# A change to a kernel

A Trainium2 kernel in raw Bass for eight cores. Each change is traced through the code before it is run; then its result is given, and at the end why.

## The inputs

From the reference program:

~~~python
D_MODEL = 1024
BATCH = 8
SEQ = 2048
DEPTH = 4
N_MIXERS = 2
CONV_WIDTH = 3
ML_HEADS = 4
ML_V_DIM = D_MODEL // ML_HEADS
ML_QK_DIM = ML_V_DIM // 2
ML_QK_W = ML_HEADS * ML_QK_DIM
ML_V_W = ML_HEADS * ML_V_DIM
ML_IN_W = 2 * ML_QK_W + 2 * ML_V_W + 2 * ML_HEADS
ML_CHUNK = 64
GATE_SOFTCAP = 15.0
D_FF = ((8 * D_MODEL // 3 + 127) // 128) * 128
EPS = 1e-6
kernel_name = "hybrid_shortconv_mlstm_convffn_adaln"
def setup_inputs(seed: int = 0) -> dict:
    key = jax.random.key(seed)
    ks = jax.random.split(key, 24)
    n_sc = (DEPTH + 1) // 2
    n_ml = DEPTH // 2
    d = D_MODEL
    f32 = jnp.float32
    nrm = lambda k, shape, s: jax.random.normal(k, shape, f32) * s
    return {
        "x": nrm(ks[0], (BATCH, SEQ, d), 1.0),
        "c": nrm(ks[1], (BATCH, d), 1.0),
        "ada_w": nrm(ks[2], (DEPTH, d, 6 * d), 0.2 * d ** -0.5),
        "ada_b": nrm(ks[3], (DEPTH, 6 * d), 0.02),
        "norm_mix_g": 1.0 + nrm(ks[4], (DEPTH, d), 0.05),
        "norm_ffn_g": 1.0 + nrm(ks[5], (DEPTH, d), 0.05),
        "sc_w_in": nrm(ks[6], (n_sc, d, 3 * d), d ** -0.5),
        "sc_conv_w": nrm(ks[7], (n_sc, CONV_WIDTH, d), CONV_WIDTH ** -0.5),
        "sc_w_out": nrm(ks[8], (n_sc, d, d), d ** -0.5),
        "ml_w_in": nrm(ks[9], (n_ml, d, ML_IN_W), d ** -0.5),
        "ml_b_i": nrm(ks[10], (n_ml, ML_HEADS), 0.1),
        "ml_b_f": jnp.linspace(3.0, 6.0, ML_HEADS, dtype=f32)[None, :] + nrm(ks[11], (n_ml, ML_HEADS), 0.1),
        "ml_norm_g": 1.0 + nrm(ks[12], (n_ml, ML_V_W), 0.05),
        "ml_w_out": nrm(ks[13], (n_ml, ML_V_W, d), ML_V_W ** -0.5),
        "ffn_w_up": nrm(ks[14], (DEPTH, d, 2 * D_FF), d ** -0.5),
        "ffn_conv_w": nrm(ks[15], (DEPTH, CONV_WIDTH, 2 * D_FF), CONV_WIDTH ** -0.5),
        "ffn_conv_b": nrm(ks[16], (DEPTH, 2 * D_FF), 0.02),
        "ffn_w_down": nrm(ks[17], (DEPTH, D_FF, d), D_FF ** -0.5),
        "final_norm_g": 1.0 + nrm(ks[18], (d,), 0.05),
    }
~~~

## The kernel

This version passes the check below. Parts that the changes do not touch are left out, as marked.

~~~python
import numpy as np
from contextlib import ExitStack
import concourse.bass as bass
import concourse.mybir as mybir
from concourse.bass_utils import run_bass_kernel_spmd
F32 = mybir.dt.float32
BF16 = mybir.dt.bfloat16
AF = mybir.ActivationFunctionType
ALU = mybir.AluOpType
DT_SIZE = {F32: 4, BF16: 2}
D = 1024
T = 2048
DEPTH = 4
DFF = 2816
NUP = 2 * DFF // 128
NCH = 8
HALF = 1024
TT = 512
# ... lines 19 to 23 left out
W_BYTES = 71680
ML_IN = 3080
PL = 320
P_ADAB, P_NMG, P_NFG, P_MIX, P_FCW, P_FCB = 0, 48, 56, 64, 136, 268
P_C = DEPTH * PL
P_FNG = P_C + 8
NP_COLS = P_FNG + 8
# ... lines 31 to 36 left out
def ap_ranges(ap):
# ... lines 38 to 51 left out
    if n_outer > 256:
        hi = sum((c - 1) * abs(s) for s, c in free) + 1
# ... lines 54 to 64 left out
class Sched:
# ... lines 66 to 119 left out
    def op(self, eng, fn, reads=(), writes=(), mark=True, dma=None, extra_deps=()):
# ... lines 121 to 149 left out
        for k, v in deps.items():
# ... lines 151 to 159 left out
            waits.append((k, v))
        self.ops[eng].append((waits, fn, tok if (mark or dma is not None) else None))
        self.nops += 1
        return tok
    def wait_only(self, eng, toks):
        waits = []
        for k, v in toks:
            if self.seen[eng].get(k, 0) < v:
                self.seen[eng][k] = v
                waits.append((k, v))
        self.ops[eng].append((waits, None, None))
    def act(self, out, in_, func, **kw):
        reads = [in_] + [v for k, v in kw.items() if _isap(v) and k != "accum_out"]
        writes = [out] + ([kw["accum_out"]] if "accum_out" in kw else [])
        return self.op("act", lambda e: e.activation(out=out, in_=in_, func=func, **kw), reads, writes)
    def tt(self, out, in0, in1, op):
        return self.op("dve", lambda e: e.tensor_tensor(out=out, in0=in0, in1=in1, op=op), [in0, in1], [out])
    def tt_pool(self, out, in0, in1, op):
        return self.op("pool", lambda e: e.tensor_tensor(out=out, in0=in0, in1=in1, op=op), [in0, in1], [out])
    def copy_pool(self, out, in_):
        return self.op("pool", lambda e: e.tensor_copy(out=out, in_=in_), [in_], [out])
    def stt(self, out, in0, scalar, in1, op0, op1):
        reads = [in0, in1] + ([scalar] if _isap(scalar) else [])
        return self.op("dve", lambda e: e.scalar_tensor_tensor(out=out, in0=in0, scalar=scalar, in1=in1, op0=op0, op1=op1),
                       reads, [out])
    def ts(self, out, in0, s1, s2, op0, op1=None):
        reads = [in0] + [s for s in (s1, s2) if _isap(s)]
        if op1 is None:
            return self.op("dve", lambda e: e.tensor_scalar(out=out, in0=in0, scalar1=s1, scalar2=None, op0=op0), reads, [out])
        return self.op("dve", lambda e: e.tensor_scalar(out=out, in0=in0, scalar1=s1, scalar2=s2, op0=op0, op1=op1), reads, [out])
# ... lines 190 to 201 left out
    def mm(self, out, lhsT, rhs, start, stop, mark):
        return self.op("pe", lambda e: e.matmul(out, lhsT=lhsT, rhs=rhs, start=start, stop=stop),
                       [lhsT, rhs], [out], mark=mark)
    def group(self, out, lhs_list, rhs_list):
        n = len(lhs_list)
        for k in range(n):
            self.mm(out, lhs_list[k], rhs_list[k], k == 0, k == n - 1, k == n - 1)
    def transpose(self, out, in_, ident):
        return self.op("pe", lambda e: e.transpose(out, in_, ident), [in_, ident], [out])
    def dma(self, eng, out, in_, sem, writes=None, after=()):
        w = writes if writes is not None else ([] if _is_dram(out) else [out])
        r = [] if _is_dram(in_) else [in_]
        return self.op(eng, lambda e: e.dma_start(out=out, in_=in_), r, w, dma=sem, extra_deps=after)
# ... lines 215 to 235 left out
def build_program(layer_ids, final_norm=True):
    nl = len(layer_ids)
# ... lines 238 to 240 left out
    dr = {}
    dr["xT"] = nc.dram_tensor("xT", [D, T], F32, kind="ExternalInput").ap()
    dr["params"] = nc.dram_tensor("params", [128, NP_COLS], F32, kind="ExternalInput").ap()
    dr["consts"] = nc.dram_tensor("consts", [128, 512], F32, kind="ExternalInput").ap()
    dr["ada_w"] = nc.dram_tensor("ada_w", [nl, D, 6 * D], F32, kind="ExternalInput").ap()
    dr["ada_t"] = nc.dram_tensor("ada_t", [nl, 6 * D, D], F32, kind="ExternalInput").ap()
    dr["c_rows"] = nc.dram_tensor("c_rows", [128, D], F32, kind="ExternalInput").ap()
    dr["ffn_w_up"] = nc.dram_tensor("ffn_w_up", [nl, D, 2 * DFF], F32, kind="ExternalInput").ap()
    dr["ffn_w_down"] = nc.dram_tensor("ffn_w_down", [nl, DFF, D], F32, kind="ExternalInput").ap()
    if sc_layers:
        dr["sc_w_in"] = nc.dram_tensor("sc_w_in", [len(sc_layers), D, 3 * D], F32, kind="ExternalInput").ap()
        dr["sc_w_out"] = nc.dram_tensor("sc_w_out", [len(sc_layers), D, D], F32, kind="ExternalInput").ap()
    if ml_layers:
        dr["ml_w_in"] = nc.dram_tensor("ml_w_in", [len(ml_layers), D, ML_IN], F32, kind="ExternalInput").ap()
        dr["ml_w_out"] = nc.dram_tensor("ml_w_out", [len(ml_layers), D, D], F32, kind="ExternalInput").ap()
    yT = nc.dram_tensor("yT", [D, T], F32, kind="ExternalOutput").ap()
    with ExitStack() as es:
        S = Sched(nc, es)
        def sb(name, shape, dt):
            return es.enter_context(nc.sbuf_tensor(name, shape, dt))
        x_sb = sb("x_sb", [128, NCH, T], F32)
        h_sb = sb("h_sb", [128, 2, NCH, HALF], BF16)
        work = sb("work", [128, W_BYTES // 2], BF16)
        ring = sb("ring", [128, NS, NCH, 512], BF16)
        params = sb("params_sb", [128, NP_COLS], F32)
        consts = sb("consts_sb", [128, 256], F32)
        ident_bf = sb("ident_bf", [128, 128], BF16)
        ones_bf = sb("ones_bf", [128, 128], BF16)
# ... lines 269 to 275 left out
        ps = es.enter_context(nc.psum_tensor("ps", [128, 8, 512], F32))
# ... lines 277 to 279 left out
        def view(t, boff, shape, dt):
            n = 1
            for s in shape:
                n *= s
            nb = n * DT_SIZE[dt]
            a = t[:, boff // 2:(boff + nb) // 2]
            if dt != BF16:
                a = a.bitcast(dt)
            if len(shape) == 1:
                return a
            names = " ".join("d%d" % i for i in range(len(shape)))
            kw = {"d%d" % i: shape[i] for i in range(len(shape) - 1)}
            return a.rearrange("p (%s) -> p %s" % (names, names), **kw)
# ... lines 293 to 304 left out
        actv = cv_([22, HALF], BF16)
# ... lines 306 to 308 left out
        rs_v = cv_([2, 512], F32)
# ... lines 310 to 317 left out
        yb_sc = cv_([NCH, HALF], BF16)
        cv_ = Carver(0)
        yb_ml = cv_([8, 8, 128], BF16)
# ... lines 321 to 345 left out
        ld_sem = [S.dma_sem("ld%d" % i) for i in range(4 * NCH)]
# ... lines 347 to 351 left out
        crow_sem = S.dma_sem("crow")
        S.dma("sp", params[:, :], dr["params"], misc_sem)
        S.dma("sp", consts[:, 0:128], dr["consts"][:, 128:256], misc2_sem)
        S.dma("sp", consts[:, 128:256], dr["consts"][:, 384:512], cst_sem[0])
        S.dma("pool", ident_bf[:, :], dr["consts"][:, 0:128], cst_sem[1])
        S.dma("pool", ones_bf[:, :], dr["consts"][:, 384:512], cst_sem[2])
        xTv = dr["xT"].rearrange("(c p) t -> p c t", p=128)
        gates = ((), [(ring_sem[0], 16)], [(ring_sem[2], 32)], [(ring_sem[2], 32)])
        for n in range(4):
            for c in range(NCH):
                hs = slice(n * TT, (n + 1) * TT)
                S.dma("sp", x_sb[:, c, hs], xTv[:, c, hs], ld_sem[NCH * n + c], after=gates[n])
        for h in range(HEADS):
# ... lines 365 to 371 stand in the diff
            i = state["issued"]
            src, kc, ncols = blocks[i]
            s = i % NS
            if kc < 0:
                dst = ring[:, s, :, :].rearrange("p k n -> p (k n)").rearrange("p (m k) -> p m k", m=4)
                S.dma("pool", dst, src, ring_sem[s], writes=[ring[:, s, :, :]])
            elif isinstance(src, tuple):
                for n, part in enumerate(src):
                    cs = slice(n * ncols, (n + 1) * ncols)
                    S.dma("pool", ring[:, s, 0:kc, cs], part, (ring_sem, ring2_sem)[n][s], writes=[ring[:, s, :, cs]])
            else:
                S.dma("pool", ring[:, s, 0:kc, 0:ncols], src, ring_sem[s], writes=[ring[:, s, :, :]])
            state["issued"] += 1
        def wblock(w_ap, r0, nrows, c0, ncols):
            src = w_ap[r0:r0 + nrows, c0:c0 + ncols].rearrange("(kc p) n -> p kc n", p=128)
            blocks.append((src, nrows // 128, ncols))
            return len(blocks) - 1
        def wblock_rows(w_ap, r0):
            src = w_ap[r0:r0 + 512, :].rearrange("(m p) k -> p m k", p=128)
            blocks.append((src, -1, 1024))
            return len(blocks) - 1
        def wblock_two(w_ap, c0s, n):
            src = tuple(w_ap[0:D, c0:c0 + n].rearrange("(kc p) n -> p kc n", p=128) for c0 in c0s)
            blocks.append((src, D // 128, n))
            return len(blocks) - 1
        def use_block(bi, hold=0):
            assert bi == state["consumed"], (bi, state["consumed"])
            while state["issued"] < min(len(blocks), bi + NS - hold):
                issue_next()
            state["consumed"] += 1
            return ring[:, bi % NS, :, :]
        def done_block(bi):
            while state["issued"] < min(len(blocks), bi + 1 + NS):
                issue_next()
# ... lines 406 to 417 left out
        def next_bank():
            b = min(BANKS, key=lambda p: bank_use[p])
            touch(b)
            return ps[:, b, :]
        def pcol(col):
            return params[:, col:col + 1]
        def wchunks(slot, m, nk=NCH):
            return [slot[:, k, m * 128:(m + 1) * 128] for k in range(nk)]
        def hcols(hf, sl):
            return [h_sb[:, hf, k, sl] for k in range(NCH)]
        def ada_parts(li):
            l = layer_ids[li]
            slot_l = l % 2
            pb = l * PL
            psa = ps[:, 4, 448:496]
            def reg(j, on_dve=False):
                if on_dve:
                    return wblock_rows(dr["ada_t"][li], j * 512)
                return wblock(dr["ada_w"][li], 0, D, j * 512, 512)
            def consume(j, bi):
                slot = use_block(bi)
                for m in range(4):
                    q = 4 * j + m
# ... lines 441 to 452 stand in the diff
                lo, hi = 4 * j, 4 * j + 4
                S.tt(mods[:, slot_l, lo:hi], src[:, lo:hi], params[:, pb + P_ADAB + lo:pb + P_ADAB + hi], ALU.add)
                a8 = mods[:, slot_l, hi - 8:hi]
                if j in (3, 9):
                    pg = P_NMG if j == 3 else P_NFG
                    S.stt(a8, a8, 1.0, params[:, pb + pg:pb + pg + 8], ALU.add, ALU.mult)
                if j in (5, 11):
                    S.ts(a8, a8, 1.0, None, ALU.add)
            return reg, consume, consume_dve
        ada0 = ada_parts(0)
        def ada_head():
# ... lines 464 to 475 stand in the diff
            S.act(rsv, rsv, AF.Exp, scale=-0.5)
        def apply_step(hf, t2, c, gm_ap, sh_ap, on_pool=False):
            tok = slice(hf * HALF + t2 * TT, hf * HALF + (t2 + 1) * TT)
            tn = tmpn_v[:, c % 2, :]
            S.stt(tn, x_sb[:, c, tok], gm_ap[:, c:c + 1], rs_v[:, t2, :], ALU.mult, ALU.mult)
            dst = h_sb[:, hf, c, t2 * TT:(t2 + 1) * TT]
            if on_pool:
                S.ts_pool(dst, tn, sh_ap[:, c:c + 1], 1.0, ALU.add, ALU.mult)
            else:
                S.act(dst, tn, AF.Identity, bias=sh_ap[:, c:c + 1], scale=1.0)
        def norm_direct(hf, t2, dst):
            tok = slice(hf * HALF + t2 * TT, hf * HALF + (t2 + 1) * TT)
            for c in range(NCH):
                S.act(dst(c), x_sb[:, c, tok], AF.Square)
# ... lines 490 to 495 stand in the diff
            tok = slice(hf * HALF + t2 * TT, hf * HALF + (t2 + 1) * TT)
            xs = x_sb[:, c, tok]
            S.stt(xs, xs, params[:, P_FNG + c:P_FNG + c + 1], rs_v[:, t2, :], ALU.mult, ALU.mult)
        yTv = yT.rearrange("(c p) t -> p c t", p=128)
        stores = []
        def store(c, lo, hi):
            stores.append(S.dma("sp", yTv[:, c, lo:hi], x_sb[:, c, lo:hi], st_sem))
        def final_sum(t2):
            pn = next_bank()
            S.group(pn, [ones_bf[:, :]] * NCH, [h_sb[:, 1, c, t2 * TT:(t2 + 1) * TT] for c in range(NCH)])
            rstd_from(pn, rs_v[:, t2, :])
        class Side:
            def __init__(self, hf, gm_ap=None, sh_ap=None, dve_sum=False, pool_add=False):
                self.a, self.b = [], []
                self.dve_sum = dve_sum
                for t2 in range(2):
                    for c in range(NCH):
# ... lines 513 to 522 left out
            def square(self, hf, t2, c):
# ... lines 524 to 526 left out
                else:
                    S.act(tmpn_v[:, c % 2, :], x_sb[:, c, tok], AF.Square)
                    add = S.tt if self.dve_sum else S.tt_pool
# ... lines 530 to 536 left out
            def tick_b(self):
                if self.a:
                    self.a.pop(0)()
                elif self.b:
                    self.b.pop(0)()
            def rest(self):
                while self.a or self.b:
                    self.tick_b()
        def xupdate(pb_ap, mc, hf, t2, gate_ap):
            tok = slice(hf * HALF + t2 * TT, hf * HALF + (t2 + 1) * TT)
            xs = x_sb[:, mc, tok]
            S.stt(xs, pb_ap, gate_ap[:, mc:mc + 1], xs, ALU.mult, ALU.add)
        def conv3(dst, src, w_cols):
            w0, w1, w2 = w_cols
            n = HALF
            S.ts(dst, src[:, 2:2 + n], w2, None, ALU.mult)
            S.stt(dst, src[:, 1:1 + n], w1, dst, ALU.mult, ALU.add)
            S.stt(dst, src[:, 0:n], w0, dst, ALU.mult, ALU.add)
        def halo_in(dst2, halo_ap, hf):
            if hf == 0:
# ... lines 557 to 564 stand in the diff
                    for m in range(4):
                        mc = 4 * cg + m
                        pb_ap = next_bank()
                        S.group(pb_ap, wchunks(slots[cg], m), [rhs_fn(k, t2) for k in range(NCH)])
                        xupdate(pb_ap, mc, hf, t2, gate)
# ... lines 570 to 578 stand in the diff
            pb = l * PL
            w_in = dr["sc_w_in"][j]
            seq = []
            first = li == 0 and hf == 0
            naj = [0]
            def with_ada(entry):
                aj = None
                if li == 0:
                    aj = ({2: 4, 4: 5} if hf == 0 else {0: 6, 1: 7, 2: 8, 3: 9}).get(naj[0])
                naj[0] += 1
                seq.append(entry + (aj, None if aj is None else ada0[0](aj)))
            for i in range(2):
                for a in range(2):
                    f0 = 4 * i + 2 * a
# ... lines 593 to 600 stand in the diff
                        side.tick_b()
                    elif li > 0 and (kind != "a" or ngrp[0] % 2 == 0):
                        side.tick_b()
                for kind, f0, bi, aj, abi in seq:
                    slot = use_block(bi)
                    if kind == "a" and first and f0 == 0:
                        halo_in(sc_pr[:, 0, 0:2], halo_pr[:, 0, :], hf)
                        halo_in(sc_pr[:, 1, 0:2], halo_pr[:, 1, :], hf)
# ... lines 609 to 617 stand in the diff
                                        o = 2 * part + n
                                        S.mm(pbs[n], slot[:, k, o * 128:(o + 1) * 128], h_sb[:, hf, k, hs], k == 0, k == NCH - 1, k == NCH - 1)
                                for m in range(2):
                                    if part == 0:
                                        S.act(sc_gc[:, m, hs], pbs[m], AF.Copy)
                                    else:
                                        S.tt(sc_pr[:, m, 2 + t2 * TT:2 + (t2 + 1) * TT], pbs[m], sc_gc[:, m, hs], ALU.mult)
                        for m in range(2):
                            conv3(sc_cv[:, m, :], sc_pr[:, m, :], [pcol(pb + P_MIX + jj * 8 + m) for jj in range(3)])
                            S.copy(halo_pr[:, m, :], sc_pr[:, m, 1024:1026])
                        ngrp[0] += 8
                    elif kind == "a":
                        for m2 in range(2):
# ... lines 631 to 633 left out
                            for t2 in range(2):
                                hs = slice(t2 * TT, (t2 + 1) * TT)
                                pb_ap = next_bank()
                                S.group(pb_ap, wchunks(slot, m2), hcols(hf, hs))
                                S.act(sc_gc[:, m, hs], pb_ap, AF.Copy)
                                tick("a")
                            for t2 in range(2):
                                pb_ap = next_bank()
                                S.group(pb_ap, wchunks(slot, 2 + m2), hcols(hf, slice(t2 * TT, (t2 + 1) * TT)))
                                S.tt(sc_pr[:, m, 2 + t2 * TT:2 + (t2 + 1) * TT], pb_ap, sc_gc[:, m, t2 * TT:(t2 + 1) * TT], ALU.mult)
                                tick("a")
                            conv3(sc_cv[:, m, :], sc_pr[:, m, :], [pcol(pb + P_MIX + jj * 8 + f) for jj in range(3)])
                            S.copy(halo_pr[:, f, :], sc_pr[:, m, 1024:1026])
                    else:
                        for m in range(4):
                            for t2 in range(2):
                                hs = slice(t2 * TT, (t2 + 1) * TT)
                                pb_ap = next_bank()
                                S.group(pb_ap, wchunks(slot, m), hcols(hf, hs))
                                S.tt(yb_sc[:, f0 + m, hs], pb_ap, sc_cv[:, m, hs], ALU.mult)
                                tick("b")
# ... lines 655 to 661 stand in the diff
            pb = l * PL
            w_up = dr["ffn_w_up"][li]
            w_dn = dr["ffn_w_down"][li]
            todo = []
            if li == 0 and hf == 0:
# ... lines 667 to 678 stand in the diff
                nblk[0] += 1
                extra = None
                if nblk[0] in spots and todo:
                    a, aj = todo.pop(0)
                    extra = (a, aj, a[0](aj, spots[nblk[0]]), spots[nblk[0]])
                seq.append((entry, extra))
            for i in range(6):
                ncols = 512 if i < 5 else 256
                with_ada(("v", i, ncols, wblock(w_up, 0, D, DFF + 512 * i, ncols)))
                with_ada(("g", i, ncols, wblock(w_up, 0, D, 512 * i, ncols)))
            nup = len(seq)
            tail = li + 1 == nl and hf == 1
# ... lines 691 to 712 left out
            def run():
# ... lines 714 to 716 left out
                if tail:
                    for i in range(2):
                        dst = h_sb[:, 0, 4 * i:4 * i + 4, :].rearrange("p c n -> p (c n)").rearrange("p (k n) -> p k n", k=8)
                        S.dma("pool", dst, w_dn[i * 1024:(i + 1) * 1024, 0:512].rearrange("(kc p) n -> p kc n", p=128), dn_sem[i])
# ... lines 721 to 735 left out
                for (kind, i, ncols, bi), extra in seq[:nup]:
                    slot = use_block(bi, hold=1 if ada_q else 0)
                    for m in range(ncols // 128):
# ... lines 739 to 743 left out
                        for t2 in range(2):
                            hs = slice(t2 * TT, (t2 + 1) * TT)
# ... lines 746 to 748 left out
                        if hf == 0:
                            S.act(acc, psf[:, o:o + 1024], AF.Identity, scale=w2, bias=bc)
                        else:
                            for e in range(2):
                                S.act(acc[:, e:e + 1], psf[:, o + e:o + e + 1], AF.Identity, scale=w2, bias=corr_u[:, q, e:e + 1])
                            S.act(acc[:, 2:1024], psf[:, o + 2:o + 1024], AF.Identity, scale=w2, bias=bc)
                        if hf == 0:
                            S.act(halo_u[:, :, q], psf[:, o + 1022:o + 1024], AF.Copy)
                        flush()
                        S.stt(acc[:, 1:1024], psf[:, o:o + 1023], w1, acc[:, 1:1024], ALU.mult, ALU.add)
                        S.stt(acc[:, 2:1024], psf[:, o:o + 1022], w0, acc[:, 2:1024], ALU.mult, ALU.add)
                        if kind == "g":
                            pend.append((acc, accv[:, m, :], jj))
                            if i > 0:
                                side.tick_a()
                    done_block(bi)
                    ada_step(extra)
                flush()
# ... lines 767 to 815 stand in the diff
                    for m in range(4):
                        mc = 4 * cg + m
                        for t2 in range(2):
                            hs = slice(t2 * TT, (t2 + 1) * TT)
                            pb_ap = next_bank()
                            S.group(pb_ap, wchunks(slot, m, nk), [actv[:, kb * 8 + k, hs] for k in range(nk)])
                            xupdate(pb_ap, mc, hf, t2, gate)
                            ada_tick()
                            if t2 == 1:
                                side.tick_b()
                    done_block(bi)
                    ada_step(extra)
                side.rest()
            return run
        def mlstm_phase(li, hf, md, side):
            l = layer_ids[li]
            j = ml_layers.index(l)
# ... lines 833 to 849 stand in the diff
                        S.memset(t, 0.0)
                    S.memset(sig[:, 0, :], 0.0)
                else:
                    S.copy(sig[:, 0, :], sig[:, 8, :])
                slot = use_block(b_g)
                pg = next_bank()[:, 0:64]
                for c8 in range(8):
                    S.group(pg[:, c8 * 8:(c8 + 1) * 8], hcols(hf, slice(c8 * 128, (c8 + 1) * 128)),
                            [slot[:, k, 0:8] for k in range(NCH)])
                done_block(b_g)
                S.tt(G1, pg, params[:, pb + P_MIX + 8:pb + P_MIX + 72], ALU.add)
                S.act(TH.rearrange("p c g -> p (c g)"), G1, AF.Tanh, scale=1.0 / 15.0)
                S.act(E4, TH[:, :, 4:8], AF.Exp, scale=-15.0)
                S.act(Lp, E4, AF.Ln, bias=one_col, scale=1.0)
                S.ts(IGt, TH[:, :, 0:4], 15.0, None, ALU.mult)
                def proj_dmajor(which, slot):
                    for m in range(HEADS):
                        for t2 in range(2):
                            hs = slice(t2 * TT, (t2 + 1) * TT)
                            pb_ap = next_bank()
                            S.group(pb_ap, wchunks(slot, m), hcols(hf, hs))
                            d_ = yb_ml[:, t2 * 4:(t2 + 1) * 4, (m if which == "q" else 4 + m), :]
                            src = pb_ap.rearrange("p (a b) -> p a b", a=4)
                            S.act(d_, src, AF.Copy, scale=(DK ** -0.5 if which == "q" else 1.0))
                            side.tick_b()
                            if which == "q":
# ... lines 876 to 883 stand in the diff
                S.mm(ps[:, 4, 64:96], tri_f, Lf, True, True, True)
                S.mm(ps[:, 4, 96:128], ones_f, Lf, True, True, True)
                S.ts(sig[:, 1:9, :], ptot, 0.5, None, ALU.mult)
                S.tt(X3[:, 0], pcum, sig[:, 1:9, :], ALU.subtract)
                S.tt(X3[:, 1], IGt, X3[:, 0], ALU.add)
                S.stt(X3[:, 2], sig[:, 1:9, :], -1.0, sig[:, 0:8, :], ALU.mult, ALU.subtract)
                S.act(EX.rearrange("p a c h -> p (a c h)"), X3.rearrange("p a c h -> p (a c h)"), AF.Exp)
                S.copy(exb, EX[:, 1])
# ... lines 892 to 898 stand in the diff
                pT = ps[:, 1, :].bitcast(BF16)
                pNum = ps[:, 2:4, :].rearrange("p b (h v) -> p (b h) v", h=2)
                pSm = ps[:, 4, :]
                pP = ps[:, 5, :].rearrange("p (h v) -> p h v", h=2)
                vb = [0]
                def cbf_step(c, h):
                    S.ts_pool(Cbf[:, h, :], C32[:, h, :], EX[:, 2, c, h:h + 1], 1.0, ALU.mult, ALU.mult)
                def nbf_step(c):
                    S.tt(nbf, n32, EX[:, 2, c, :], ALU.mult)
                def step_s(c):
                    for h in range(HEADS):
                        S.mm(pS[:, h, :], yb_ml[:, c, 4 + h, :], yb_ml[:, c, h, :], True, True, h == HEADS - 1)
                    S.tt(AT[:, c % 2], pS, tri4[:, :, :], ALU.mult)
                def step_k(c):
                    for h in range(HEADS):
                        S.transpose(pT[:, h * 128:(h + 1) * 128], yb_ml[:, c, 4 + h, :], ident_bf[:, :])
                    S.act(KT[:, c % 2].rearrange("p h d -> p (h d)"), pT[:, 0:512], AF.Copy)
                def step_v(c, i):
                    pb_ap = ps[:, 6 + vb[0] % 2, :]
# ... lines 918 to 945 left out
                def step_o(n):
                    t2, m = n // 8, n % 8
                    pb_ap = ps[:, 6 + vb[0] % 2, :]
# ... lines 949 to 953 left out
                def step_p(c, i):
                    for hh in range(2):
                        h = 2 * i + hh
                        S.mm(pP[:, hh, :], KT[:, c % 2, h, :], VS[:, c % 3, h, :], True, True, hh == 1)
                    if i == 1:
                        for h in range(HEADS):
                            S.mm(pSm[:, 4 + h:5 + h], KT[:, c % 2, h, :], exb[:, c, h:h + 1], True, True, h == HEADS - 1)
                    for hh in range(2):
                        h = 2 * i + hh
                        S.stt(C32[:, h, :], C32[:, h, :], EX[:, 2, c, h:h + 1], pP[:, hh, :], ALU.mult, ALU.add)
                        if c < 7:
                            cbf_step(c + 1, h)
                    if i == 1:
                        S.tt(n32, n32, EX[:, 2, c, :], ALU.mult)
                        S.tt(n32, n32, pSm[:, 4:8], ALU.add)
                        if c < 7:
                            nbf_step(c + 1)
# ... lines 971 to 983 left out
                def o_group():
                    step_o(n_o[0])
                    n_o[0] += 1
                for c in range(8):
                    if c < 7:
                        step_s(c + 1)
                        step_v(c + 1, 0)
                        if c == 6:
                            done_block(b_v[0])
                    else:
                        o_group()
# ... lines 995 to 1003 stand in the diff
                    if c < 7:
                        step_v(c + 1, 1)
# ... lines 1006 to 1012 stand in the diff
                    side.tick_b()
                for bi in b_o:
                    done_block(bi)
                for b in (5, 0, 1, 2, 3):
# ... lines 1017 to 1023 stand in the diff
        S.memset(eps_col[:, :], EPS)
        S.memset(one_col[:, :], 1.0)
        mhalf = sb("mhalf", [128, HEADS], F32)
        S.memset(mhalf[:, :], -0.5)
        mhalf = mhalf[:, :]
        eps_col = eps_col[:, :]
        one_col = one_col[:, :]
        def norm_cols(l, which):
            md = mods[:, l % 2, :]
            return (md[:, 8:16], md[:, 0:8]) if which == 1 else (md[:, 32:40], md[:, 24:32])
        sequence = [ada_head()]
        for li, l in enumerate(layer_ids):
            md = mods[:, l % 2, :]
            mixer = shortconv_phase if l % 2 == 0 else mlstm_phase
            ml = l % 2 == 1
            sequence.append(mixer(li, 0, md, Side(1, *norm_cols(l, 1), dve_sum=True, pool_add=ml)))
            sequence.append(mixer(li, 1, md, Side(0, *norm_cols(l, 2), dve_sum=True, pool_add=ml)))
            last = li + 1 == nl
            for hf in range(2):
                if hf == 0:
                    side = Side(1, *norm_cols(l, 2))
                elif not last:
                    side = Side(0, *norm_cols(layer_ids[li + 1], 1))
                else:
                    side = Side(0)
# ... lines 1049 to 1051 left out
        S.wait_only("sp", [stores[-1]])
# ... lines 1053 to 1132 left out
~~~

## The check

Each version is built for the chip and then run in the instruction-level simulator with its race detector on. The run must end, and the outputs must be finite and agree with the reference within bounds. A version can fail by a data race, a semaphore race, a deadlock, NaN or inf, wrong values, a read of memory that it has not written, or a refusal by the build. The simulator fills memory that was never written with NaN and refuses most reads of bytes that still belong to an earlier tile.

## Change 1, to the kernel above

~~~diff
--- before.py
+++ after.py
@@ -365,7 +365,6 @@
             S.copy(tri4[:, h, :], tri_f)
         S.act(condT[:, :], params[:, P_C:P_C + 8], AF.Silu)
         c_tmp = view(work, 45056, [D], F32)
-        S.dma("sp", c_tmp, dr["c_rows"], crow_sem)
         blocks = []
         state = {"issued": 0, "consumed": 0}
         def issue_next():
@@ -441,12 +440,12 @@
                     S.group(psa[:, q:q + 1], wchunks(slot, m), [condT[:, k:k + 1] for k in range(NCH)])
                 done_block(bi)
                 finish(j, psa)
-            def consume_dve(j, bi):
-                slot = use_block(bi).rearrange("p k n -> p (k n)").rearrange("p (m k) -> p m k", m=4)
+            def consume_dve(j, bi, guest=False):
+                slot = use_block(bi, hold=2 if guest else 0).rearrange("p k n -> p (k n)").rearrange("p (m k) -> p m k", m=4)
                 def one(m):
                     q = 4 * j + m
                     S.stt_acc(slot[:, m, :], slot[:, m, :], cond_b, mods[:, slot_l, q:q + 1])
-                    if m == 3:
+                    if m == 3 and not guest:
                         done_block(bi)
                 return [lambda m=m: one(m) for m in range(4)] + [lambda: finish(j, mods[:, slot_l, :])]
             def finish(j, src):
@@ -464,12 +463,14 @@
             bis = [ada0[0](j) for j in range(4)]
             def run():
                 norm_stats(0, 0)
+                pre_step(0)
                 for j, bi in enumerate(bis):
-                    if j == 3:
+                    if j == 2:
                         norm_stats(0, 1)
+                        pre_step(1)
                     ada0[1](j, bi)
-                for c in range(NCH):
-                    apply_step(0, 0, c, *norm_cols(layer_ids[0], 1))
+                for t2 in range(2):
+                    post_step(t2, *norm_cols(layer_ids[0], 1))
             return run
         def rstd_from(pn, rsv):
             S.act(rsv, pn, AF.Ln, scale=1.0 / D, bias=eps_col)
@@ -490,6 +491,18 @@
             pn = next_bank()
             S.group(pn, [ones_bf[:, :]] * NCH, [dst(c) for c in range(NCH)])
             rstd_from(pn, rs_v[:, t2, :])
+        xr_v = view(work, 26624, [NCH, HALF], F32)
+        def pre_step(t2):
+            for c in range(NCH):
+                S.tt(xr_v[:, c, t2 * TT:(t2 + 1) * TT], x_sb[:, c, t2 * TT:(t2 + 1) * TT], rs_v[:, t2, :], ALU.mult)
+        def post_step(t2, gm_ap, sh_ap):
+            for c in range(NCH):
+                dst = h_sb[:, 0, c, t2 * TT:(t2 + 1) * TT]
+                src = xr_v[:, c, t2 * TT:(t2 + 1) * TT]
+                if c % 3 == 2:
+                    S.act(dst, src, AF.Identity, scale=gm_ap[:, c:c + 1], bias=sh_ap[:, c:c + 1])
+                else:
+                    S.ts(dst, src, gm_ap[:, c:c + 1], sh_ap[:, c:c + 1], ALU.mult, ALU.add)
         def norm_stats(hf, t2):
             norm_direct(hf, t2, lambda c: h_sb[:, hf, c, t2 * TT:(t2 + 1) * TT])
         def final_step(hf, t2, c):
@@ -557,8 +570,14 @@
                 S.memset(dst2, 0.0)
             else:
                 S.copy(dst2, halo_ap)
-        def outproj(wo, hf, md, side, rhs_fn, hooks=()):
+        def guest_block(li, hf):
+            if not 1 <= li < nl - 1:
+                return None
+            a = ada_parts(li + 1)
+            return (a, hf, a[0](hf, True))
+        def outproj(wo, hf, md, side, rhs_fn, hooks=(), guest=None):
             gate = md[:, 16:24]
+            guest_q = []
             slots = [use_block(bi, hold=i) for i, bi in enumerate(wo)]
             for t2 in range(2):
                 for cg in range(2):
@@ -570,9 +589,18 @@
                         if t2 * 8 + mc < len(hooks) and hooks[t2 * 8 + mc]:
                             hooks[t2 * 8 + mc]()
                         side.tick_b()
+                        if guest and (t2, mc) == (1, 2):
+                            guest_q = guest[0][2](guest[1], guest[2], True)
+                        for _ in range(2):
+                            if guest_q:
+                                guest_q.pop(0)()
             side.rest()
+            for q_ in guest_q:
+                q_()
             for bi in wo:
                 done_block(bi)
+            if guest:
+                done_block(guest[2])
         def shortconv_phase(li, hf, md, side):
             l = layer_ids[li]
             j = sc_layers.index(l)
@@ -593,8 +621,11 @@
                     with_ada(("a", f0, wblock_two(w_in, (D + f0 * 128, 2 * D + f0 * 128), 256)))
                 with_ada(("b", 4 * i, wblock(w_in, 0, D, 512 * i, 512)))
             wo = [wblock(dr["sc_w_out"][j], 0, D, 512 * cg, 512) for cg in range(2)]
+            guest = guest_block(li, hf)
             def run():
                 ngrp = [0]
+                if li == 0 and hf == 1:
+                    S.dma("sp", c_tmp, dr["c_rows"], crow_sem)
                 def tick(kind):
                     ngrp[0] += 1
                     if li == 0 and (ngrp[0] > 27 if first else ngrp[0] > 14):
@@ -609,9 +640,6 @@
                         for part in range(2):
                             for t2 in range(2):
                                 hs = slice(t2 * TT, (t2 + 1) * TT)
-                                if part == 0 and t2 == 1:
-                                    for k in range(NCH):
-                                        apply_step(0, 1, k, *norm_cols(l, 1))
                                 pbs = [next_bank() for _ in range(2)]
                                 for k in range(NCH):
                                     for n in range(2):
@@ -655,7 +683,7 @@
                     done_block(bi)
                     if abi is not None:
                         ada0[1](aj, abi)
-                outproj(wo, hf, md, side, lambda k, t2: yb_sc[:, k, t2 * TT:(t2 + 1) * TT])
+                outproj(wo, hf, md, side, lambda k, t2: yb_sc[:, k, t2 * TT:(t2 + 1) * TT], guest=guest)
             return run
         def ffn_phase(li, hf, md, ada_li, side):
             l = layer_ids[li]
@@ -667,12 +695,11 @@
                 todo += [(ada0, 10), (ada0, 11)]
             if ada_li is not None:
                 ada = ada_parts(ada_li[0])
-                n0 = 4 if ada_li[1] == 6 and li == 0 else ada_li[1]
-                n1 = 4 if ada_li[1] == 0 and li == 0 else ada_li[1] + 6
-                if n1 == 12 and li == 0:
-                    n1 = 10
-                todo += [(ada, n) for n in range(n0, n1)]
-            spots = {4: False, 8: False, 13: True, 14: True, 15: True, 16: True}
+                if li == 0:
+                    todo += [(ada, n) for n in (range(0, 3) if hf == 0 else range(3, 8))]
+                else:
+                    todo += [(ada, n) for n in (range(2, 7) if hf == 0 else range(7, 12))]
+            spots = {4: False, 8: False, 13: True, 14: True, 16: True}
             seq = []
             nblk = [0]
             def with_ada(entry):
@@ -767,49 +794,53 @@
                 gate = md[:, 40:48]
                 if tail:
                     slots = early + [use_block(seq[nup + i][0][3], hold=i) for i in range(4)]
-                    for t2 in range(2):
-                        hs = slice(t2 * TT, (t2 + 1) * TT)
-                        def wt(mc, k):
-                            return slots[3 * (mc // 4) + k // 8][:, k % 8, (mc % 4) * 128:(mc % 4 + 1) * 128]
-                        if t2 == 0:
+                    tiles = ((0, 512), (512, 768), (768, 1024))
+                    def wt(mc, k):
+                        return slots[3 * (mc // 4) + k // 8][:, k % 8, (mc % 4) * 128:(mc % 4 + 1) * 128]
+                    def rs_of(lo, hi):
+                        return rs_v.rearrange("p t n -> p (t n)")[:, lo:hi]
+                    def tile_sum(lo, hi):
+                        pn = next_bank()[:, 0:hi - lo]
+                        S.group(pn, [ones_bf[:, :]] * NCH, [h_sb[:, 1, c, lo:hi] for c in range(NCH)])
+                        rstd_from(pn, rs_of(lo, hi))
+                    def tile_final(c, lo, hi):
+                        xs = x_sb[:, c, HALF + lo:HALF + hi]
+                        S.stt(xs, xs, params[:, P_FNG + c:P_FNG + c + 1], rs_of(lo, hi), ALU.mult, ALU.mult)
+                        store(c, HALF + lo, HALF + hi)
+                    for n, (lo, hi) in enumerate(tiles):
+                        if n == 0:
                             pbs = [next_bank() for _ in range(3)]
-                            for lo, hi in ((0, 18), (18, 22)):
+                            for k0, k1 in ((0, 18), (18, 22)):
                                 for mc in range(3):
-                                    for k in range(lo, hi):
-                                        S.mm(pbs[mc], wt(mc, k), actv[:, k, hs], k == 0, k == 21, k == 21)
+                                    for k in range(k0, k1):
+                                        S.mm(pbs[mc], wt(mc, k), actv[:, k, lo:hi], k == 0, k == 21, k == 21)
                         for mc in range(NCH):
-                            if t2 == 0 and mc < 3:
+                            if n == 0 and mc < 3:
                                 pb_ap = pbs[mc]
                             else:
-                                pb_ap = next_bank()
-                                S.group(pb_ap, [wt(mc, k) for k in range(22)], [actv[:, k, hs] for k in range(22)])
-                            xupdate(pb_ap, mc, hf, t2, gate)
-                            S.act(h_sb[:, 1, mc, hs], x_sb[:, mc, HALF + t2 * TT:HALF + (t2 + 1) * TT], AF.Square)
-                            if t2 == 0:
+                                pb_ap = next_bank()[:, 0:hi - lo]
+                                S.group(pb_ap, [wt(mc, k) for k in range(22)], [actv[:, k, lo:hi] for k in range(22)])
+                            xs = x_sb[:, mc, HALF + lo:HALF + hi]
+                            S.stt(xs, pb_ap, gate[:, mc:mc + 1], xs, ALU.mult, ALU.add)
+                            S.act(h_sb[:, 1, mc, lo:hi], xs, AF.Square)
+                            if n == 0:
                                 for _ in range(3):
                                     side.tick_b()
-                            else:
-                                if mc == 0:
-                                    side.rest()
+                            elif mc == 0:
+                                side.rest()
+                                if n == 1:
                                     for c in range(NCH):
                                         store(c, 0, HALF)
-                                    final_sum(0)
-                                else:
-                                    final_step(1, 0, mc - 1)
-                                    store(mc - 1, HALF, HALF + TT)
-                                if mc == 4:
-                                    S.act(x_sb[:, mc, HALF + TT:T], x_sb[:, mc, HALF + TT:T], AF.Copy, scale=pcol(P_FNG + mc))
-                    final_sum(1)
-                    final_step(1, 0, NCH - 1)
-                    store(NCH - 1, HALF, HALF + TT)
-                    for mc in (4, 0, 1, 2, 3, 5, 6, 7):
-                        if mc != 4:
-                            final_step(1, 1, mc)
-                        else:
-                            xs = x_sb[:, mc, HALF + TT:T]
-                            S.tt_pool(xs, xs, rs_v[:, 1, :], ALU.mult)
-                    for mc in (0, 1, 4, 2, 3, 5, 6, 7):
-                        store(mc, HALF + TT, T)
+                                tile_sum(*tiles[n - 1])
+                            else:
+                                tile_final(mc - 1, *tiles[n - 1])
+                        if n == 2:
+                            tile_final(NCH - 1, *tiles[1])
+                        elif n == 1:
+                            tile_final(NCH - 1, *tiles[0])
+                    tile_sum(*tiles[2])
+                    for c in range(NCH):
+                        tile_final(c, *tiles[2])
                     return
                 for di, ((cg, kb, nk, bi), extra) in enumerate(seq[nup:]):
                     slot = use_block(bi, hold=1 if ada_q else 0)
@@ -833,17 +864,17 @@
             pb = l * PL
             w_in = dr["ml_w_in"][j]
             b_g = wblock(w_in, 0, D, 3072, 8)
-            late = ada_parts(li) if li == 1 and hf == 1 else None
+            late = ada_parts(li) if li == 1 else None
             b_late = []
             b_q = wblock(w_in, 0, D, 0, 512)
-            if late:
-                b_late.append(late[0](10))
             b_k = wblock(w_in, 0, D, 512, 512)
             if late:
-                b_late.append(late[0](11))
+                for n in range(2):
+                    b_late.append(late[0](8 + 2 * hf + n))
             b_v = [wblock(w_in, 0, D, 1024 + 512 * i, 512) for i in range(2)]
             b_o = [wblock(w_in, 0, D, 2048 + 512 * i, 512) for i in range(2)]
             wo = [wblock(dr["ml_w_out"][j], 0, D, 512 * cg, 512) for cg in range(2)]
+            guest = guest_block(li, hf)
             def run():
                 if hf == 0:
                     for t in (C32, Cbf, n32, nbf):
@@ -876,8 +907,6 @@
                                 side.tick_b()
                 proj_dmajor("q", use_block(b_q))
                 done_block(b_q)
-                if late:
-                    late[1](10, b_late[0])
                 pcum = ps[:, 4, 64:96].rearrange("p (c h) -> p c h", c=8)
                 ptot = ps[:, 4, 96:128].rearrange("p (c h) -> p c h", c=8)
                 Lf = Lp.rearrange("p c h -> p (c h)")
@@ -892,7 +921,8 @@
                 proj_dmajor("k", use_block(b_k))
                 done_block(b_k)
                 if late:
-                    late[1](11, b_late[1])
+                    for n in range(2):
+                        late[1](8 + 2 * hf + n, b_late[n])
                 v_slot = [use_block(b_v[0]), use_block(b_v[1], hold=1)]
                 o_slot = [use_block(b_o[0], hold=2), use_block(b_o[1], hold=3)]
                 pS = ps[:, 0, :].rearrange("p (h t) -> p h t", h=HEADS)
@@ -995,9 +1025,12 @@
                         step_t(3)
                     step_num(c)
                     post_a(c)
-                    if c > 0:
+                    if 0 < c < 7:
                         o_group()
-                    step_p(c, 0)
+                    if c < 7 or hf == 0:
+                        step_p(c, 0)
+                    if c == 7:
+                        o_group()
                     if 4 <= c < 7:
                         step_t(c - 4)
                     post_b(c)
@@ -1006,7 +1039,8 @@
                         if c == 6:
                             done_block(b_v[1])
                         step_k(c + 1)
-                    step_p(c, 1)
+                    if c < 7 or hf == 0:
+                        step_p(c, 1)
                     post_c(c)
                     o_group()
                     side.tick_b()
@@ -1017,7 +1051,7 @@
                     touch(b)
                 hooks = [(lambda c=c: step_t(c, None)) for c in range(4, 8)]
                 hooks = [h_ for hk in hooks for h_ in (hk, None)]
-                outproj(wo, hf, md, side, lambda k, t2: yb_ml[:, t2 * 4:(t2 + 1) * 4, k, :], hooks)
+                outproj(wo, hf, md, side, lambda k, t2: yb_ml[:, t2 * 4:(t2 + 1) * 4, k, :], hooks, guest)
             return run
         eps_col = sb("eps_col", [128, 1], F32)
         one_col = sb("one_col", [128, 1], F32)
~~~

### Trace

1. Hunks in order.
 - Setup: the `c_tmp` DMA leaves the `sp` queue (`work` bytes 45056–49151, `crow_sem`).
 - `consume_dve` gains `guest`, with `hold=2` and no `done_block`.
 - `ada_head` uses `pre_step` and `post_step` through the new `xr_v`, 8×1024×4 = 32768 bytes at `work` 26624–59391.
 - `guest_block` and `outproj` add one adaLN row block (ring slot, `mods`).
 - `shortconv_phase`: `c_tmp` loads at li 0, hf 1; the mid-phase `apply_step` loop is removed.
 - `ffn_phase`: new `todo` ranges; `spots` loses 15.
 - Tail: tiles of 512, 256 and 256 columns (`rs_v`, PSUM, `x_sb`, `st_sem`).
 - `mlstm_phase`: late blocks 8–11; `step_p(7, ·)` skipped for hf 1; one `o_group` moved.

2. Who reads `c_tmp`, and could that be traced before the new load? The reader that makes `cond_b` is left out. In the passing code the load sat on `sp` behind x loads gated by `[(ring_sem[2], 32)]`. The second landing in slot 2 needs block 2 consumed by PE, after `norm_stats(0, 0)`, whose squares run on ACT. An ACT read of `c_tmp` traced at setup would have stood ahead of those squares and closed a cycle. So the read comes later, and `ada_head` and the printed shortconv code hold none. The first DVE use of `cond_b` is in the layer 0 ffn (spot 13), after shortconv hf 1. The new load precedes that.

3. Is the new load ordered with `xr_v`, which covers the same bytes? `S.dma` gives `c_tmp` as its write, and `S.tt`, `S.act` and `S.ts` give the `xr_v` slices as reads and writes to the same `op` bookkeeping. Both views come from `work`. The load is traced after every `post_step`, so it waits for those reads that share its bytes. Shortconv hf 1 leaves those bytes alone: the old load already had to survive both shortconv halves.

4. Head. For t2=0, `norm_stats` writes squares to `h_sb[:,0,c,0:512]` and the rstd to `rs_v[:,0,:]`; `pre_step(0)` multiplies fp32 by fp32 in SBUF. Blocks 0 and 1 are consumed, then t2=1 at j=2 needs x columns 512–1023, gated only on `ring_sem[0]` ≥ 16. Block 0 was issued at j=0, so this cannot wait on block 2. After j=3, `finish` has made `mods[:, 8:16]` the scale; 0:8 came from j 0 and 1. `post_step` then writes all of `h_sb[:,0]`; c = 2 and 5 go to ACT with `[P,1]` scale and bias, the others to DVE. Every half-0 column therefore exists before the shortconv, and the removed `apply_step` loop is covered.

5. Does `xr_v` lie on `rs_v` or `eps_col`? `eps_col` is its own tensor. `rs_v` is carved from `work` after `actv` (22×1024×2 = 45056 bytes) and three unseen lines. If it began below 59392, `pre_step` would overwrite the statistics. The deciding lines are left out, so this stays a residual risk. Later shortconv writes onto `xr_v` bytes are tracked accesses made after the reads.

6. The guest block. In layers li 1 and 2 the registration order is wo0, wo1, guest, and consumption is the same, so the assertion in `use_block` holds. With wo0 = b the guest is b+2, and `hold=2` issues only indices below b+NS. Slot b is not refilled while `wo` is in use. NS is at least 5, since four blocks are already held in the mLSTM and `hold=3` must still issue its block, so the guest block itself is issued. At (t2, mc) = (1, 2) five closures are queued; two pop at mc 2, two at mc 3, one at mc 4. `done_block` follows in order wo0, wo1, guest, after every reader is traced. No slot refill can pass an untraced read.

7. Is `cond_b` alive in a mixer? `c_tmp` is loaded once, and layers 1 and 2 already used `cond_b` in ffn after mixers had run in between. The destination `mods` slot is `(l+1)%2`, whose previous owner, layer l−1, has finished.

8. adaLN coverage.
 - Layer 1: ffn 0 hf 0 takes ada0 10 and 11, then 0–2 (five items, five spots); hf 1 takes 3–7; late takes 8, 9 in hf 0 and 10, 11 in hf 1.
 - Layers 2 and 3: guest takes 0 and 1, ffn takes 2–6 and 7–11.
 - All twelve are made once, in order, so the two-block adjustments in `finish` at 3, 5, 9 and 11 find their partner ready.

9. Deadlines. Layer 1's j=3 lands at spot 4 of ffn 0 hf 1. Could a side apply need it sooner? `tick_a` is left out, but `tick_b` empties `a` before `b`, and printed `tick_b` calls come in the down projection, blocks 13–18. If `tick_a` only serves `a`, the applies come after block 4; even a mixed list has 16 entries in `a` first, and only four ticks precede block 4's step. Columns 24:40 (j 6–9) are complete before mixer hf 1's side. Gate 40:48 is complete before ffn 1. The final row block, at spot 16, has two down blocks of eight ticks left for five closures.

10. mLSTM. Registration is g, q, k, late, late, v, v, o, o, and the late pair is consumed just after `done_block(b_k)`. PE writes bank 4 columns 448–495 while `pcum` and `ptot` lie in 64–127. The Trainium skill on PSUM says `first_mm` clears written bits and not data, and both regions come from completed groups, so the earlier values stay; they were also read before the k projection. Skipping `step_p(7, ·)` in hf 1 drops only updates of `C32` and `n32`, both cleared by `S.memset` at the next mLSTM layer's hf 0, if there is one. In hf 0 the update is kept for the carry. `o_group` runs once at c=0, twice at c=1–6 and three times at c=7: 1 + 12 + 3 = 16, as before.

11. Tail. At n=0 three banks accumulate 18 then 4 blocks with one start each; 512 columns fill one bank. At n=1, mc=0, `side.rest()` precedes `tile_sum(0, 512)`, so the side's use of `rs_v` is over in trace order. mc=1–7 finalise chunks 0–6 and the trailing call does chunk 7. n=2 does the same for 512–767, and the last loop covers 768–1023. All columns are scaled and stored once. Squares read `xs` before `tile_final` rewrites it. `rs_of` flattens contiguous bytes.

12. Stores: 8 + 24 = 32 on `st_sem`. Completion is not FIFO, as the Trainium skill on DMA states, so could the last wait pass early? `stores[-1]` carries the last counted value; if that is 32×16 = 512, all increments are needed. Every store reads a range that nothing later writes, so no intermediate value need be waited for.

13. Weighing: no fault follows from the printed lines. The riskiest new access is the `xr_v` write at 26624–59391. Its overlap with `c_tmp` is closed by the moved `S.dma("sp", c_tmp, dr["c_rows"], crow_sem)`; its distance from `rs_v` rests on unseen lines. Wrong values from that overlap are the main alternative. The forecast is a pass.

Verdict before the run: it passes the check (chance of passing: 83 in 100).

### Result

The version passed the check. It also gave the right result on a Trainium2 chip.

## Why change 1 passed

A near version deadlocked:

~~~text
DeadlockException: Deadlock detected!
simulate(): machine quiescent with 5 timeline(s) still parked — deadlock:
  Core 0: SP waits for PL, PL waits for PE, PE waits for DVE, DVE waits for SP.
  Core 0: SP is stuck at I-29482 (EventSemaphore, just before kernel.py:214): ring2 (Sem107) is 16 and must be >= 32. PL I-27107 (DMACopy, kernel.py:214) would add 16, but comes 6 instructions after I-27101, where PL is stuck; 62 more instructions would add to it.
[cut]
~~~

From that version to this one:

~~~diff
--- before.py
+++ after.py
@@ -366,5 +366,4 @@
         S.act(condT[:, :], params[:, P_C:P_C + 8], AF.Silu)
         c_tmp = view(work, 45056, [D], F32)
-        S.dma("sp", c_tmp, dr["c_rows"], crow_sem)
         blocks = []
         state = {"issued": 0, "consumed": 0}
@@ -442,10 +441,10 @@
                 done_block(bi)
                 finish(j, psa)
-            def consume_dve(j, bi):
-                slot = use_block(bi).rearrange("p k n -> p (k n)").rearrange("p (m k) -> p m k", m=4)
+            def consume_dve(j, bi, guest=False):
+                slot = use_block(bi, hold=2 if guest else 0).rearrange("p k n -> p (k n)").rearrange("p (m k) -> p m k", m=4)
                 def one(m):
                     q = 4 * j + m
                     S.stt_acc(slot[:, m, :], slot[:, m, :], cond_b, mods[:, slot_l, q:q + 1])
-                    if m == 3:
+                    if m == 3 and not guest:
                         done_block(bi)
                 return [lambda m=m: one(m) for m in range(4)] + [lambda: finish(j, mods[:, slot_l, :])]
@@ -592,5 +591,5 @@
                         side.tick_b()
                         if guest and (t2, mc) == (1, 2):
-                            guest_q = guest[0][2](guest[1], guest[2])
+                            guest_q = guest[0][2](guest[1], guest[2], True)
                         for _ in range(2):
                             if guest_q:
@@ -601,4 +600,6 @@
             for bi in wo:
                 done_block(bi)
+            if guest:
+                done_block(guest[2])
         def shortconv_phase(li, hf, md, side):
             l = layer_ids[li]
@@ -624,4 +625,6 @@
             def run():
                 ngrp = [0]
+                if li == 0 and hf == 1:
+                    S.dma("sp", c_tmp, dr["c_rows"], crow_sem)
                 def tick(kind):
                     ngrp[0] += 1
~~~

The riskiest spot is `xr_v`, bytes 26624–59391 of `work`, which contains all of `c_tmp`, 45056–49151. With 4096 bytes per chunk, `c_tmp` covers the second half of chunk 4 and the first half of chunk 5, so `pre_step(0)` meets it at c = 5.

In the near version the load stood at setup, on `sp` behind x loads gated by `[(ring_sem[2], 32)]`. The multiply at c = 5 is traced later, so by the kernel's own dependency tracking it waits for that load: "DVE waits for SP". SP is stuck on ring2, 16 where 32 is needed, which fits that gate. The second landing in slot 2 needs PE to consume block 2, and "PL waits for PE". PE waits for DVE, likely because `finish(0, psa)`, which reads bank 4, stands behind `pre_step(0)` on the vector queue. The message does not name these pairs.

Moving the load to `if li == 0 and hf == 1:` removes DVE's wait on SP. The other lines that differ hold back refills around the guest block; guests exist only at li 1 and 2, so they have no part in this deadlock at the head. The load then waits for the `post_step` reads of its bytes, traced much earlier, and `cond_b` is first needed in layer 0's ffn at spot 13. The rule is the kernel's order by overlapping bytes plus in-order queues, shown by the code and the message.

The trace in hindsight. The forecast was right. Step 3 decided it: the moved load is traced after every `xr_v` read and waits for those of its bytes, so no `xr_v` write waits for it. It did not say that the old place would have closed a cycle through the x-load gate.

Step 6 is false in "NS is at least 5": with four blocks held and `hold=3`, issue runs to b+NS−1 and must reach b+3, so the printed code gives at least 4. The guest argument still holds.

Steps 2, 3, 5 and 9 rested on left-out lines: the maker of `cond_b`, the shortconv's bytes, the place of `rs_v`, and `Side` with `tick_a`. The pass settles, for this schedule, the doubt about `rs_v` and the deadlines.

To carry over. When a new scratch view overlaps the target of an early DMA, check what that DMA queues behind: a write ordered after it inherits every gate ahead of it on its queue, and may itself be needed to open one.
